# A change to a kernel

A Trainium2 kernel in raw Bass. Each change is traced through the code before it is run; then its result is given, and at the end why.

## The inputs

From the reference program:

~~~python
D_MODEL = 1024
BATCH = 1
SEQ = 512
DEPTH = 1
N_META = 16
FOURIER_GROUPS = 4
FOURIER_GROUP_DIM = 128
FOURIER_WIDTH = FOURIER_GROUPS * FOURIER_GROUP_DIM
CONV_HEADS = 8
CONV_HEAD_DIM = 64
CONV_WIDTH = CONV_HEADS * CONV_HEAD_DIM
CONV_TAPS = 3
N_BRANCHES = 2
D_FF = 2816
RMS_EPS = 1e-6
IN_COLS = FOURIER_WIDTH + 3 * CONV_WIDTH + N_BRANCHES * D_MODEL
DILATED_PATTERNS = ((128, 1), (512, 4), (2048, 16))
N_GROUPS = len(DILATED_PATTERNS)
HEADS_PER_GROUP = 4
N_HEADS_A = N_GROUPS * HEADS_PER_GROUP
HEAD_DIM = 128
QKV_WIDTH = N_HEADS_A * HEAD_DIM
ATTN_OUT = HEADS_PER_GROUP * HEAD_DIM
CONV_DIM = D_MODEL
CONV_WIDTH_2 = 31
FFN_CONV_WIDTH = 3
N_BUCKETS = 32
MAX_DISTANCE = 2048
IN_WIDTH = 3 * QKV_WIDTH + 2 * CONV_DIM + 2 * D_MODEL
LN_EPS = 1e-5
NEG_INF = -1e30
_drawn_inputs = setup_inputs
def setup_inputs(seed=0):
    out = dict(first_inputs(seed))
    for name, value in second_inputs(seed + 1).items():
        if name != "x":
            out[name + "_2"] = value
    return out
def setup_inputs(seed=0):
    import zlib
    import numpy as np
    out = dict(_drawn_inputs(seed))
    spreads = {}
    factors = {'b_gates': 8.0,
     'conv_b_mix': 7.19,
     'g_mix_post': 3.018,
     'g_ffn_pre': 2.872,
     'conv_b_ffn': 5.981,
     'g_ffn_post': 14.79,
     'b_gate_2': 38.48,
     'conv_ln_b_2': 55.926,
     'ffn_conv_b_2': 23.197,
     'rel_bias_2': 3.258,
     'conv_dw_b_2': 31.187,
     'conv_ln_g_2': 23.206,
     'norm_mix_pre_2': 4.672,
     'norm_mix_post_2': 17.342,
     'norm_ffn_pre_2': 4.257,
     'norm_ffn_post_2': 19.8}
    for name, (base, spread) in spreads.items():
        noise = np.random.default_rng([zlib.crc32(name.encode()), seed]).standard_normal(out[name].shape)
        drawn = base * np.exp(spread * noise) if base else spread * noise
        out[name] = __import__('jax').numpy.asarray(drawn.astype(out[name].dtype))
    for name, factor in factors.items():
        out[name] = (out[name] * factor).astype(out[name].dtype)
    return out
~~~

## The kernel

This version passes the check below. Parts that the changes do not touch are left out, as marked.

~~~python
from contextlib import ExitStack
import numpy as np
import concourse.bass as bass
from concourse import mybir
P = 128
D = 1024
KD = D // P
SEQ = 512
N_META = 16
L1 = N_META + SEQ
CUT = 12
N1 = L1 - CUT
# ... lines 13 to 23 left out
QB = SEQ // P
TAPS = 31
# ... lines 26 to 40 left out
for _name, _dc, _dt, _dg in PHASES:
    C0[_name], T0[_name], G0[_name] = _c, _t, _g
# ... lines 43 to 51 left out
for _name, _w in VECS:
    VCOL[_name] = _n
# ... lines 54 to 57 left out
for _name, _w in (("h1", 8), ("yb", 4), ("yf", 4), ("merged", 8), ("h1f", 16), ("f1", KFF), ("x2", 16), ("h2", 8),
                  ("attn", HEADS), ("silu", 8), ("mixed", 8), ("h2f", 16), ("f2", KFF)):
    _n += _w
    READY[_name] = _n
SQ = {}
_n = 0
for _name, _w in (("post1", 12), ("post1f", 10), ("ln", 8), ("post2", 12), ("post2f", 10)):
    SQ[_name] = _n
# ... lines 66 to 68 left out
UPDATE_AT = {"post1": 0, "post1f": 16, "post2": 32, "post2f": 48}
HALF_TILES = {"post1": (4, 5, 6, 7), "post1f": (6, 7), "post2": (4, 5, 6, 7), "post2f": (6, 7)}
HALF_AT = {"post1": 0, "post1f": 4, "post2": 6, "post2f": 10}
REMOVED_AFTER = {4: {-1: 0, 1: 1, 3: 2, 5: 3}, 2: {-1: 0, 5: 1}}
ADDED_AFTER = {4: {-1: 0, 2: 1, 3: 2, 5: 3}, 2: {-1: 0, 5: 1}}
NORMS = {"pre1": (L1 // 6, 6), "post1": (N1 // 6, 3), "pre1f": (N1 // 6, 6), "post1f": (P, 2), "pre2": (P, QB),
         "ln": (P, QB), "post2": (P, 2), "pre2f": (P, QB), "post2f": (P, 2)}
NTH = {}
# ... lines 77 to 82 stand in the diff
GATES_FROM = 36
ATT_AT = (10, 20, 30, 40)
R = 4
TILE_BANK = [n % 4 if n < GATES_FROM else (2, 3, 0)[n % 3] for n in range(SLOTS)]
FREE_AT = [max([m + 1 for m in range(n) if TILE_BANK[m] == TILE_BANK[n]], default=n - 3) for n in range(SLOTS)]
LR = SEQ // R
NAT_AT = (3 * 256, 0, 256, 512)
RES_AT = 3 * 256 + P
# ... lines 91 to 94 left out
def in_slot(n):
    for kind, starts, count in (("v", V_FROM, QB), ("qk", QK_FROM, 2 * NG)):
        for i, first in enumerate(starts):
            if first <= n < first + count:
                return kind, i, n - first
# ... lines 100 to 117 left out
STAT = 4
SUMS_AT = 496
SLOTS_W = 4
PAIRS_OF = {"u": (0, 3, 1, 0), "up1": (0, 3, 1, 0, 3, 1, 2, 0, 3, 1, 2, 3),
# ... lines 122 to 126 left out
def two_block_kernel(nc, x_in, w_in, vec_in, dftc_in, dftp_in, onehot_in, rel_in, out):
# ... lines 128 to 132 left out
    with ExitStack() as ctx:
        def sem(name):
            return ctx.enter_context(nc.semaphore(name))
        at = [(nc.sbuf_base + 511) // 512 * 512]
        def put(name, shape, dt=F32, offset=None):
            size = int(np.prod(shape[1:])) * 4
            if offset is None:
                offset = at[0]
                at[0] += (size + 31) // 32 * 32
            assert offset + size <= nc.sbuf_usable_end, (name, offset + size)
            return nc.alloc_sbuf_tensor_at(name, list(shape), dt, offset=offset)
        raw_at = at[0]
# ... lines 145 to 147 left out
        x_at = at[0]
# ... lines 149 to 152 left out
        ones = put("ones", [P, P])
        ident = put("ident", [P, P])
        sq = put("sq", [P, 2, L1])
        acc = put("acc", [P, L1])
        rstd = put("rstd", [P, L1])
        tmp = put("tmp", [P, 2, L1])
        work_at = at[0]
        work = put("work", [P, 4, L1])
        stage = put("stage", [P, 2, 544])
        small = put("small", [P, 16])
        peaks = put("peaks", [P, 8])
        head_stats = put("head_stats", [P, 2, 8, 2])
        heads_m, heads_l = head_stats[:, :, :, 0], head_stats[:, :, :, 1]
        lowest = put("lowest", [P, 8])
        shares = put("shares", [P, 2, 8])
# ... lines 168 to 175 stand in the diff
        b_at = o
        b_g = put("b_g", [P, KF, N1], offset=o)
        o += KF * N1 * 4
# ... lines 179 to 228 left out
        bias = put("bias", [P, 512], offset=o)
# ... lines 230 to 232 left out
        ps = ctx.enter_context(nc.psum_tensor("ps", [P, 8, 512], F32))
# ... lines 234 to 255 left out
        root_ready = sem("root_ready")
        inv_ready = sem("inv_ready")
        spread_ready = sem("spread_ready")
        rstd_ready = sem("rstd_ready")
        res_ready = sem("res_ready")
# ... lines 261 to 266 left out
        set_up = sem("set_up")
        vstep = sem("vstep")
# ... lines 269 to 305 left out
        def tile_psum(pair, two):
            return ps[:, 2 * pair:2 * pair + 2, 0:H1] if two else ps[:, pair, :]
        def stat(name, h=None):
            w, blocks = NORMS[name]
# ... lines 310 to 315 stand in the diff
            return max(i - 1, 0) * P, (i + 1) * P
        def turn_blocks(t):
            out, at_ = [], 0
            for kind, i in TURNS[t]:
# ... lines 320 to 324 left out
                for n, (g, kb, src) in enumerate(pairs):
                    out.append((kind, i, g, kb, src, at_, n == 0, n == len(pairs) - 1))
                    at_ += P
# ... lines 328 to 334 left out
        def _(sp):
# ... lines 336 to 346 left out
            for h in range(2):
                for k in range(KD):
                    if h and k < TAIL_POOL:
                        sp.wait_ge(tail_added, k + 1)
                    else:
                        sp.wait_ge(res_ready, UPDATE_AT["post2f"] + (KD - TAIL_POOL if h else 0) + k + 1)
# ... lines 353 to 357 left out
        def _(pool):
            pool.memset(ones[:, :], 1.0).then_inc(set_up, 1)
            pool.memset(ident[:, :], 0.0).then_inc(set_up, 1)
            pool.memset(folded[:, :, :, :], 0.0).then_inc(set_up, 1)
            pool.memset(cin1[:, :, 0:1], 0.0).then_inc(set_up, 1)
            pool.memset(cin1[:, :, N1 + 1:N1 + 2], 0.0).then_inc(set_up, 1)
            pool.memset(stage[:, :, N1:N1 + 2], 0.0).then_inc(set_up, 1)
            pool.memset(small[:, 2:3], RMS_EPS).then_inc(set_up, 1)
            pool.memset(small[:, 3:4], LN_EPS).then_inc(set_up, 1)
# ... lines 367 to 374 stand in the diff
            pool.wait_ge(bias_copied, NG)
            for g in range(NG):
                pool.dma_start(bias_dram[g * HEADS:(g + 1) * HEADS, :],
                               bias_rows[g * HEADS:(g + 1) * HEADS, g, :]).then_inc(bias_stored, 16)
# ... lines 379 to 387 left out
            def load_bias(j):
                for g in range(NG):
                    c0, c1 = ((0, 256), (256, 384), (384, 512))[g]
                    pool.dma_start(
                        bias[:, c0:c1],
# ... lines 393 to 414 left out
        def _(pe):
            def three_passes(pair, slot, w_at, k, operand, spans, start, stop):
                hi_part, lo_part = operand
                cols = slice(w_at * P, (w_at + 1) * P)
                for n, (w, xx) in enumerate(((whi, hi_part), (whi, lo_part), (wlo, hi_part))):
                    for h, (a, b) in enumerate(spans):
                        bank = 2 * pair + h if len(spans) == 2 else pair
# ... lines 422 to 424 left out
            def half_passes(bank, at_, slot, w_at, k, operand, span, start, stop):
                hi_part, lo_part = operand
                a, b = span
                cols = slice(w_at * P, (w_at + 1) * P)
# ... lines 429 to 443 left out
            def norm_tiles(phase, operand, spans, ready, norm, lags=(0, 0, 0)):
# ... lines 445 to 459 left out
                sum_channels(norm)
                for n in range(len(lags), len(pairs)):
                    before = [m for m in range(n) if pairs[m] == pairs[n]]
                    one_piece_tile(phase, n, n % 4, pairs[n], before[-1] + 1 if before else 0, operand, spans,
                                   (lambda: spread_inverse(norm)) if n == 3 else None)
            def halved_tiles(phase, norm, steps, operand, spans, banks, free):
                for h in range(2):
                    at = 0
                    for n, kts, k0, t, first, final in steps:
                        if h == 0:
                            pe.wait_ge(w_split, C0[phase] + n + 1)
                        if (h, t) in free:
                            pe.wait_ge(*free[h, t])
# ... lines 473 to 480 stand in the diff
                                               first and k == 0, final and k == kts - 1)
                            at += 1
                        if h == 1:
                            last.then_inc(w_used, 1)
                        elif final:
                            last.then_inc(half_done, 1)
            def norm_tiles_by_halves(phase, operand, spans, ready, post, pre, row):
                pairs = PAIRS_OF[phase]
                def three(p, k, h):
                    bank, at_ = (2 * pairs[p] + h, 0) if phase == "up1" else (pairs[p], h * SEQ // 2)
                    return half_passes(bank, at_, p, k, k, operand, spans[h], k == 0, k == KD - 1)
# ... lines 492 to 507 left out
                spread_inverse(post, 1)
# ... lines 509 to 556 left out
            def down_tiles(dn, post, f_name):
# ... lines 558 to 578 left out
                steps = [(20, 6, 2 * KD, 0, False, True), (21, KD, 0, 1, True, False), (22, KD, KD, 1, False, False),
                         (23, 6, 2 * KD, 1, False, True)]
                halved_tiles(dn, post, steps, (fh, fl), half2, banks, {})
# ... lines 582 to 586 left out
            def sum_channels(name, h=None):
                w, blocks = NORMS[name]
                bank, first = (stat_bank(name), 0) if h is None else (STAT + h, h * blocks)
                if name in SQP:
                    pe.wait_ge(sqp_used, SQP[name] + KD)
                elif h is None:
# ... lines 593 to 602 stand in the diff
                pe.wait_ge(sq_used, 2 + SQ[name] + KD + 1)
                for b in range(blocks):
                    pe.matmul(ps[0:w, b, SUMS_AT:SUMS_AT + 1], acc[:, (blocks + b) * w:(blocks + b + 1) * w],
                              ones[:, 0:1], start=True, stop=False)
            def last_sums(name):
                w, blocks = NORMS[name]
                n = SQ[name] + KD + 1
                pe.wait_ge(sq_ready, n + 1)
                for b in range(blocks):
                    last = pe.matmul(ps[0:w, b, SUMS_AT:SUMS_AT + 1], sq[:, n % 2, b * w:(b + 1) * w],
                                     ones[:, 0:1], start=False, stop=True)
# ... lines 614 to 626 stand in the diff
                for a in range(2):
                    pe.wait_ge(tile_read, tile + (T0[phase] + a - 3))
                    last = product(pair + a, slot, 4 * a, 4, 0, operand, spans, True, True)
                last.then_inc(w_used, 1)
            def ffn(up, dn, operand, row, halves_, h_name, f_name, before, norm, after):
                norm_tiles_by_halves(up, operand, halves_, READY[h_name] - 2 * KD, before, norm, row)
                tiles_after_norm(up, 2 * KFF, operand, row)
# ... lines 634 to 638 left out
            half2 = [(0, SEQ // 2), (SEQ // 2, SEQ)]
            def spread_bias(g):
                for h in range(2):
                    last = pe.matmul(ps[0:NG * HEADS, 4 + 2 * (g % 2) + h, 0:BIAS_W // 2], rel[:, :],
                                     onehot[:, g, h * BIAS_W // 2:(h + 1) * BIAS_W // 2], start=True, stop=True)
                last.then_inc(bias_sums, 1)
            pe.wait_ge(set_up, 10)
            norm_tiles("u", (xh, xl), all1, 0, "pre1", (0, 2, 4))
            def channel_dft(p):
                half = P // 2
                if p:
                    pe.wait_ge(dft_rows_read, p)
                for r in range(RT):
                    for h in range(2):
                        even, odd = (folded[:, part, 2 * p + h, r * ROWS:(r + 1) * ROWS] for part in range(2))
                        both = ps[0:ROWS, STAT + r, 0:2 * P].rearrange("p (q h c) -> p h q c", q=2, h=2)[:, h]
                        pe.matmul(both, even, dftc[:, 0:P].rearrange("p (q c) -> p q c", q=2), start=True, stop=True)
                        c0 = 2 * P + half * h
                        last = pe.matmul(ps[0:ROWS, STAT + r, c0:c0 + half], odd, dftc[:, P:P + half],
                                         start=True, stop=True)
                last.then_inc(dft_rows, 1)
            def row_dft(p):
                pe.wait_ge(dft_rows_read, p + 1)
                for q, bank in enumerate((0, 1, 2 + p)):
                    if p and q < 2:
                        pe.wait_ge(dft_even, q + 1)
                    for r in range(RT):
                        last = pe.matmul(ps[:, bank, 0:HALF1], pa[p][0:ROWS, r, q, :], dftp[0:ROWS, r, q // 2, :],
# ... lines 667 to 728 left out
            def nat_scores(j):
# ... lines 730 to 732 left out
                for i in range(QB):
                    k0, k1 = nat_keys(i)
                    bank, at_ = 4 + NAT_AT[i] // SEQ, NAT_AT[i] % SEQ
# ... lines 736 to 738 left out
            def res_scores(j):
                if j:
                    pe.wait_ge(operand_ready, READY["h2"] + j)
                for r in range(R):
                    for g in (1, 2):
                        at_ = 256 * (r % 2) + P * (g - 1)
# ... lines 745 to 775 left out
            for n in range(SLOTS):
# ... lines 777 to 784 left out
                if n == MEAN_AT:
                    pe.wait_ge(mean_sum, 1)
                    pe.matmul(ps[:, MEAN_BANK, :], ones[:, :], acc[:, 0:SEQ], start=True, stop=True) \
                      .then_inc(mean_ready, 1)
                kind, i, at = in_slot(n)
                if kind == "v":
                    value_piece(n, i, at, lambda: mid_tile(n))
# ... lines 792 to 803 left out
            ffn("up2", "down2", (xh2, xl2), row2, half2, "h2f", "f2", "post2", "pre2f", "post2f")
            last_sums("post2f")
            spread_inverse("post2f", 1)
        @block.scalar
        def _(act):
# ... lines 809 to 813 left out
                act.wait_ge(w_used, n + (C0[phase] + 1))
            def square(n, src, dst):
                act.wait_ge(sq_used, n + 1)
                act.activation(dst, src, ACT.Square).then_inc(sq_ready, 1)
# ... lines 818 to 828 stand in the diff
                    act.activation(halves(rstd[:, 0:w * blocks]), stat(name), ACT.Copy).then_inc(rstd_ready, 1)
            def unscaled(phase, n, width):
                piece_used(phase, n)
                dst = ut[:, n, :] if phase == "u" else stage[:, n, 0:width] if n < 2 else tmp[:, n - 2, 0:width]
                pair = PAIRS_OF[phase][n]
                act.activation(halves(dst), ps[:, 2 * pair:2 * pair + 2, 0:width // 2], ACT.Identity) \
# ... lines 835 to 855 left out
            def cut_input():
                for k in range(KD):
                    act.wait_ge(x_landed[k], 16)
                    act.activation(xh[:, k, :], res[:, k, :], ACT.Identity, scale=vec("g_mix_pre", k)).then_inc(x_hi, 1)
# ... lines 860 to 863 left out
            def half_tile(post, t, h, bank, dst, gain):
# ... lines 865 to 867 left out
                w, blocks = NORMS[post]
# ... lines 869 to 871 left out
                act.activation(dst[:, t, h * w * blocks:(h + 1) * w * blocks], ps[:, bank, 0:w * blocks], ACT.Identity,
                               scale=vec(gain, t)).then_inc(tile_read if h else half_read, 1)
            def cut_by_halves(post, pre, phase, func, gain, a, second_half, dst):
# ... lines 875 to 877 left out
                for h in range(2):
                    for k in range(-1, KD):
                        if k >= 0:
                            if k == 0 and h == 0 and pre == "pre2":
                                act.wait_ge(w_used, C0["down1"] + 22)
                            act.wait_ge(res_ready, UPDATE_AT[post] + KD * h + k + 1)
                            act.activation(dst(k)[:, h * w:(h + 1) * w], res[:, k, a + h * w:a + (h + 1) * w],
                                           ACT.Identity, scale=vec(gain, k)).then_inc(x_hi, 1)
# ... lines 886 to 894 left out
            def staged(phase, n, slot, src, dst, func=ACT.Identity):
                act.wait_ge(stage_free, n + (G0[phase] + 1))
                act.activation(dst, src, func).then_inc(tile_read, 1)
# ... lines 898 to 957 left out
            def bias_row(g):
                act.wait_ge(bias_sums, g + 1)
                p0 = 4 + 2 * (g % 2)
                act.activation(bias_rows[:, g, :].rearrange("p (h n) -> p h n", h=2),
                               ps[0:NG * HEADS, p0:p0 + 2, 0:BIAS_W // 2], ACT.Copy).then_inc(bias_copied, 1)
# ... lines 963 to 986 left out
            for g in range(KF):
                p, q = g // 2, g % 2
                act.wait_ge(dft_done, 3 * p + q + 1)
                act.activation(tmp[:, p, q * HALF1:(q + 1) * HALF1], ps[:, q, 0:HALF1], ACT.Copy).then_inc(dft_even, 1)
# ... lines 991 to 1006 left out
            for it in range(KD):
# ... lines 1008 to 1010 left out
                act.activation(xh2[:, it, :], tmp[:, 0, 0:SEQ], ACT.Copy).then_inc(h_hi, 1)
# ... lines 1012 to 1015 left out
            def conv_out(m):
                act.wait_ge(taps_done, m + 1)
                act.activation(cin2[:, m, 0:SEQ], work[:, m % 2, 0:SEQ], ACT.Identity,
                               bias=vec("conv_dw_b_2", m)).then_inc(conv_ready, 1)
            def exps(j, kind):
                act.wait_ge(max_ready, 2 * j + kind + 1)
                for i in range(QB):
                    src = RES_AT + 256 * i if kind else NAT_AT[i]
                    width = 256 if kind or i else P
                    c = 4 * kind + i
                    act.activation(probs[:, src:src + width], probs[:, src:src + width], ACT.Exp,
                                   bias=heads_m[:, 0, c:c + 1], accum_out=heads_l[:, 0, c:c + 1]) \
# ... lines 1028 to 1031 left out
            def normalised(j, kind):
                act.wait_ge(factor_ready, j + 1)
                for i in range(QB):
                    src = RES_AT + 256 * i if kind else NAT_AT[i]
                    width = 256 if kind or i else P
                    c = 4 * kind + i
                    ins = act.activation(probs[:, src:src + width], probs[:, src:src + width], ACT.Identity,
                                         scale=factor[:, 0, c:c + 1])
                ins.then_inc(probs_ready, 1)
            def turned_probs(j, t):
# ... lines 1042 to 1045 left out
                act.activation(pt[:, t % 2, 0:width], ps[:, 4 + t % 2, 0:width], ACT.Copy).then_inc(pt_ready, 1)
            def attention_hi(j):
                act.wait_ge(pv_done, 4 * (j + 1))
                act.activation(ath[:, j, :], ps[:, 7, :], ACT.Copy).then_inc(attn_hi, 1)
            def silu(m):
                act.wait_ge(ln_ready, m + 1)
                act.activation(cin2[:, m, 0:SEQ], cin2[:, m, 0:SEQ], ACT.Silu,
                               bias=vec("conv_ln_b_2", m)).then_inc(silu_ready, 1)
# ... lines 1054 to 1056 left out
            for n in range(SLOTS):
                kind, i, at = in_slot(n)
# ... lines 1059 to 1073 left out
                else:
                    act.activation(gates2[:, at, :], tile_psum(TILE_BANK[n], False), ACT.Sigmoid,
                                   bias=vec("b_gate_2", at)) \
# ... lines 1077 to 1123 left out
            act.wait_ge(sums_ready, NTH["post2f", 1])
            act.activation(roots[:, 0, 0:2], ps[:, 0:2, SUMS_AT], ACT.Sqrt, bias=small[:, 2:3], scale=1.0 / D) \
               .then_inc(root_ready, 1)
        @block.vector
        def _(dve):
            steps = [0, 0]
            def step(instruction):
                instruction.then_inc(vstep, 1)
                steps[1] += 1
            def after_step():
                dve.wait_ge(vstep, steps[0] + steps[1])
            def loop(turns, per, body, first=0):
                total = steps[0] + steps[1]
                with dve.Fori(first, turns) as it:
                    steps[0], steps[1] = it * per + (total - first * per), 0
                    body(it)
                    assert steps[1] == per, (steps[1], per)
                steps[0], steps[1] = total + (turns - first) * per, 0
            def w_to_lo(phase, turn, n):
                slot = n % SLOTS_W
                dve.wait_ge(w_hi, turn * SLOTS_W + (C0[phase] + n + 1))
                dve.tensor_tensor(wlo[:, slot, :], raw[:, slot, :], whi[:, slot, :].bitcast(F32),
                                  ALU.subtract).then_inc(w_split, 1)
            def start_sum(width):
                step(dve.memset(acc[:, 0:width], 0.0))
                after_step()
            def add_squares(n, width, slot):
                dve.wait_ge(sq_ready, n + 1)
                dve.wait_ge(sq_used, n + 2)
                dve.tensor_tensor(acc[:, 0:width], acc[:, 0:width], sq[:, slot, 0:width], ALU.add) \
                   .then_inc(sq_used, 1)
            def add_half(post, i, h):
                tiles = HALF_TILES[post]
                n = SQ[post] + tiles[0] + len(tiles) * h + i
                w = NORMS[post][0] * NORMS[post][1]
                dve.wait_ge(sq_ready, n + 1)
                dve.wait_ge(sq_used, n + 2)
                dve.tensor_tensor(acc[:, h * w:(h + 1) * w], acc[:, h * w:(h + 1) * w], sq[:, n % 2, 0:w], ALU.add) \
                   .then_inc(sq_used, 1)
# ... lines 1163 to 1174 stand in the diff
                                         in1=hi_part.bitcast(F32), op0=ALU.mult, op1=ALU.subtract) \
                   .then_inc(operand_ready, 1)
            def inverse_of_res(phase, name, width):
                for k in range(1, KD):
                    dve.wait_ge(sqp_ready, SQP[name] + k + 1)
                    if k == 1:
                        dve.tensor_tensor(acc[:, 0:width], sq[:, 0, 0:width], sq[:, 1, 0:width], ALU.add) \
                           .then_inc(sqp_used, 2)
                    else:
                        dve.wait_ge(sqp_used, SQP[name] + k)
                        dve.tensor_tensor(acc[:, 0:width], acc[:, 0:width], sq[:, k % 2, 0:width], ALU.add) \
                           .then_inc(sqp_used, 1)
                if phase != "u":
                    w_to_lo(phase, 0, 4)
                inverse(name)
                w_to_lo(phase, 0, 4 if phase == "u" else 5)
            def updated(post, k, h, src, a):
                w = NORMS[post][0] * NORMS[post][1]
                done = UPDATE_AT[post] + KD * h + k
# ... lines 1194 to 1200 stand in the diff
            def update_by_halves(post, pre, phase, src, a, gain, hi_part, lo_part):
                w = NORMS[post][0] * NORMS[post][1]
                after = ADDED_AFTER[len(HALF_TILES[post])]
                def lower(k, h):
                    c0, c1 = h * w, (h + 1) * w
                    cut_lo(CUT_AT[pre] + KD * h + k + 1, k, gain, a + c0, a + c1, hi_part(k)[:, c0:c1],
                           lo_part(k)[:, c0:c1])
                inverse(post, 0)
# ... lines 1209 to 1215 stand in the diff
                            lower(k - 1, h)
                        if h == 0 and k in (3, 4):
                            w_to_lo(phase, 0, k - 3)
# ... lines 1219 to 1226 left out
            def scaled(phase, n, slot, dst):
                dve.wait_ge(w_used, n + (C0[phase] + 1))
                dve.tensor_tensor(dst, tile_psum(slot, False), rstd[:, 0:SEQ], ALU.mult).then_inc(tile_read, 1)
            def scaled1(phase, n, slot, dst, by):
                dve.wait_ge(w_used, n + (C0[phase] + 1))
                dve.tensor_tensor(halves(dst), tile_psum(slot, True), halves(by), ALU.mult).then_inc(tile_read, 1)
            def two_taps_more(dst, src, at_, width, w, tile, tiles, last):
                step(dve.scalar_tensor_tensor(out=dst, in0=src(at_, width), scalar=vec(w, tile), in1=dst,
                                              op0=ALU.mult, op1=ALU.add))
                after_step()
                last(dve.scalar_tensor_tensor(out=dst, in0=src(at_ + 2, width), scalar=vec(w, tile + 2 * tiles),
                                              in1=dst, op0=ALU.mult, op1=ALU.add))
            def ffn(up, dn, off, w, b, name, f_name):
                def for_gelu(instruction):
                    instruction.then_inc(a_ready, 1)
                def two_pairs(it):
                    it_n = 4 * it if isinstance(it, int) else len(PAIRS_OF[up])
                    for h in range(2):
                        dve.wait_ge(operand_ready, it * 2 + (READY[f_name] - KFF + h))
                        for s in range(2):
                            n = 2 * h + s
                            if up == "up1" and it_n + n < BY_ACT[up]:
                                dve.wait_ge(tile_read, T0[up] + n + 1)
                                src = (tmp if h else stage)[:, s, 0:N1]
                                step(dve.tensor_tensor(stage[:, s, 0:N1], src, rstd[:, 0:N1], ALU.mult))
                                after_step()
# ... lines 1253 to 1255 left out
                            else:
                                bank = PAIRS_OF[up][it_n + n] if it_n + n < len(PAIRS_OF[up]) else n
# ... lines 1258 to 1263 left out
                            row = work[:, 2 * s, 0:SEQ]
                            m = it * 2 + h
                            step(dve.tensor_scalar(row, stage[:, s, off + 1:off + 1 + SEQ],
                                                   vec(w, m + (s * KFF + 2 * KFF)), vec(b, m + s * KFF),
                                                   ALU.mult, ALU.add))
                            after_step()
                            two_taps_more(row, lambda a, n: stage[:, s, a:a + n], off, SEQ, w, m + s * KFF, 2 * KFF,
                                          for_gelu if s == 0 else step)
                        dve.wait_ge(gelu_ready, it * 2 + (h + 1 + KFF * (up == "up2")))
                        after_step()
                        step(dve.tensor_tensor(work[:, 3, 0:SEQ], work[:, 1, 0:SEQ], work[:, 2, 0:SEQ], ALU.mult))
                        after_step()
# ... lines 1276 to 1278 left out
                        after_step()
                        dve.tensor_tensor(f_lo, work[:, 3, 0:SEQ], f_hi.bitcast(F32), ALU.subtract) \
                           .then_inc(operand_ready, 1)
                dve.wait_ge(rstd_ready, 2 if up == "up1" else 5)
                first = len(PAIRS_OF[up]) // 4
                for it in range(first):
                    two_pairs(it)
                loop(KFF // 2, 14, two_pairs, first)
# ... lines 1287 to 1297 left out
            for n, free in enumerate((stage_free, stage_free, sq_used, sq_used, gate_used, gate_used)):
                dve.memset(small[:, 6 + n:7 + n], 0.0).then_inc(free, 1)
            dve.wait_ge(gain_landed, 16)
            for k in range(KD):
                dve.wait_ge(x_landed[k], 16)
                cut_lo(k + 1, k, "g_mix_pre", 0, L1, xh[:, k, :], xl[:, k, :])
                if k % 2 == 0:
# ... lines 1305 to 1311 stand in the diff
            for n in range(KF):
                if n < BY_ACT["u"]:
                    dve.wait_ge(tile_read, n + 1)
                    step(dve.tensor_tensor(ut[:, n, :], ut[:, n, :], rstd[:, 0:L1], ALU.mult))
                    after_step()
                else:
                    pair = PAIRS_OF["u"][n]
                    dve.wait_ge(w_used, n + 1)
                    dve.tensor_tensor(halves(ut[:, n, :]), ps[:, 2 * pair:2 * pair + 2, 0:HALF1],
                                      halves(rstd[:, 0:L1]), ALU.mult).then_inc(tile_read, 1)
# ... lines 1322 to 1325 left out
                step(dve.tensor_tensor(folded[:, 0, n, 1:HALF1], ahead, behind, ALU.add))
                step(dve.tensor_tensor(folded[:, 1, n, 1:HALF1], ahead, behind, ALU.subtract))
                step(dve.tensor_copy(folded[:, 0, n, 0:HALF1 + 1:HALF1], ut[:, n, 0:HALF1 + 1:HALF1]))
            after_step()
            for phase in ("c", "v", "b"):
                for n in range(KF):
                    row = cin1[:, n, 1:N1 + 1]
                    if phase == "c":
                        scaled1(phase, n, (3, 1, 0, 1)[n], row, acc[:, 0:N1])
                    elif phase == "v":
                        dve.wait_ge(tile_read, T0["v"])
                        scaled1(phase, n, n % 2, row, row)
# ... lines 1338 to 1345 left out
            def short_conv(it):
                src = cin1[:, ds(it, 1), :].rearrange("p a n -> p (a n)")
# ... lines 1348 to 1367 left out
            for g in range(KF):
# ... lines 1369 to 1371 left out
                even, odd, row = tmp[:, p, q * HALF1:(q + 1) * HALF1], ps[:, 2 + p, 0:HALF1], work[:, 1 + g % 2, 0:N1]
# ... lines 1373 to 1382 left out
            def merge(phase, name, at_, n, slot, gates, first_at, width, off, hi_part, lo_part):
                dve.wait_ge(tile_read, at_ + (T0[phase] + 1))
                dve.wait_ge(stage_free, at_ + (G0[phase] + 2))
                first = gates[:, ds(n + first_at, 1), :].rearrange("p a n -> p (a n)")
# ... lines 1387 to 1389 left out
                dve.wait_ge(stage_free, at_ + (G0[phase] + 3))
# ... lines 1391 to 1397 left out
            def first_branch(phase, at_, n, slot, gates, width, off):
                dve.wait_ge(tile_read, at_ + (T0[phase] + 1))
                gate = gates[:, ds(n, 1), :].rearrange("p a n -> p (a n)")
                dve.tensor_tensor(gate, gate, stage[:, slot, off:off + width], ALU.mult).then_inc(stage_free, 1)
# ... lines 1402 to 1433 left out
            def tap(n):
                m, t = n // TAPS, n % TAPS
                dst = work[:, m % 2, 0:SEQ]
                src = cin2[:, m, t:t + SEQ]
# ... lines 1438 to 1451 left out
            def glu(it):
                row = cin2[:, ds(it, 1), TAPS - 1:TAPS - 1 + SEQ].rearrange("p a n -> p (a n)")
# ... lines 1454 to 1457 left out
                dve.scalar_tensor_tensor(out=tmp[:, 0, 0:SEQ],
                                         in0=res[:, ds(it, 1), N_META:L1].rearrange("p a n -> p (a n)"),
                                         scalar=vec("norm_mix_pre_2", it), in1=rstd[:, 0:SEQ],
                                         op0=ALU.mult, op1=ALU.mult).then_inc(h_ready, 1)
# ... lines 1462 to 1484 left out
            def nat_biased(j):
# ... lines 1486 to 1498 left out
                dve.tensor_scalar(heads_m[:, 0, 0:4], peaks[:, 0:4], -1.0, None, ALU.mult).then_inc(max_ready, 1)
            def res_biased(j):
# ... lines 1501 to 1509 left out
                dve.tensor_scalar(heads_m[:, 0, 4:8], peaks[:, 4:8], -1.0, None, ALU.mult).then_inc(max_ready, 1)
            def shift(j):
# ... lines 1512 to 1514 left out
                dve.tensor_tensor(shares[:, :, :],
                                  lowest[:, :].rearrange("p (o c) -> p o c", o=1).broadcast_to([P, 2, 8]),
                                  heads_m[:, :, :], ALU.subtract).then_inc(shift_ready, 1)
            def share_factors(j):
# ... lines 1519 to 1525 left out
                dve.tensor_tensor(factor[:, 0, :], shares[:, 0, :], factor[:, 1, :], ALU.mult).then_inc(factor_ready, 1)
# ... lines 1527 to 1544 left out
            def layer_norm(m):
                dve.scalar_tensor_tensor(out=cin2[:, m, 0:SEQ], in0=cin2[:, m, 0:SEQ],
                                         scalar=vec("conv_ln_g_2", m), in1=rstd[:, 0:SEQ],
                                         op0=ALU.mult, op1=ALU.mult).then_inc(ln_ready, 1)
            start_sum(SEQ)
            for n in range(SLOTS):
# ... lines 1551 to 1580 left out
                if n == MEAN_AT - 1:
                    dve.wait_ge(mean_ready, 1)
                    step(dve.tensor_scalar(tmp[:, 0, 0:SEQ], ps[:, MEAN_BANK, :], 1.0 / D, None, ALU.mult))
# ... lines 1584 to 1610 left out
            update_by_halves("post2", "pre2f", "up2", mix2, N_META, "norm_ffn_pre_2", lambda k: xh2[:, k, :],
                             lambda k: xl2[:, k, :])
            inverse_of_res("up2", "pre2f", SEQ)
# ... lines 1614 to 1624 stand in the diff
                                  stat("post2f", 1).rearrange("p (o n) -> p o n", o=1).broadcast_to([P, 2, SEQ // 2]),
                                  ALU.mult).then_inc(update_ready, 2)
            for k in range(TAIL_POOL, KD):
                dve.wait_ge(update_ready, k + 1)
                cols = res[:, k, N_META + c0:L1]
                dve.tensor_tensor(cols, cols, down[:, k, c0:SEQ], ALU.add).then_inc(res_ready, 1)
def _weight_tiles(w, first=0, count=None):
    k, m = w.shape
    t = w.reshape(k // P, P, m // P, P).transpose(2, 1, 0, 3)
    return t[first:first + (count or m // P)]
def _whole(w, first=0, count=None):
    return _weight_tiles(w, first, count).reshape(-1, P, PIECE)
# ... lines 1637 to 1651 left out
def _heads(w):
    t = _whole(w, 0, 2 * NG * HEADS).reshape(2 * NG, HEADS, P, PIECE)
    def values(tiles):
        cols = np.concatenate([w[:, n * P:(n + 1) * P] for n in tiles], axis=1)
        return cols.reshape(KD // 2, 2, P, SEQ).transpose(0, 2, 1, 3).reshape(-1, P, PIECE)
# ... lines 1657 to 1725 left out
~~~

## The check

Each version is built for the chip and then run in the instruction-level simulator with its race detector on. The run must end, and the outputs must be finite and agree with the reference within bounds. A version can fail by a data race, a semaphore race, a deadlock, NaN or inf, wrong values, a read of memory that it has not written, or a refusal by the build. The simulator fills memory that was never written with NaN and refuses most reads of bytes that still belong to an earlier tile.

## Change 1, to the kernel above

~~~diff
--- before.py
+++ after.py
@@ -77,6 +77,10 @@
 for _name in NORMS:
     for _h in (0, 1) if _name.startswith("post") else (None,):
         NTH[_name, _h] = len(NTH) + 1
+SPREAD = {}
+for _name, _h in NTH:
+    if _h != 0:
+        SPREAD[_name, _h] = len(SPREAD) + 1
 SLOTS = 9 * HEADS + 16
 V_FROM = (0, 10, 26)
 QK_FROM = (4, 14, 20, 30)
@@ -168,8 +172,6 @@
         weights = put("weights", [P, 2, 8])
         factor = put("factor", [P, 2, 8])
         roots = put("roots", [P, 2, 8])
-        inv = put("inv", [P, 2, 8], F32R)
-        ident_r = put("ident_r", [P, P], F32R)
         big = (at[0] + 511) // 512 * 512
         gates1 = put("gates1", [P, 16, N1], offset=big)
         o = big + 16 * N1 * 4
@@ -310,6 +312,8 @@
             if h is not None:
                 return ps[:, STAT + h, 0:w * blocks]
             return ps[:, stat_bank(name), :] if blocks == QB else ps[:, STAT:STAT + 2, 0:w * blocks // 2]
+        def first_rstd(name):
+            return rstd[:, 0:NORMS[name][0] * NORMS[name][1]]
         def stat_bank(name):
             return MEAN_BANK if name == "ln" else STAT
         def nat_keys(i):
@@ -367,8 +371,6 @@
             pool.wait_ge(set_up, 2)
             pool.affine_select(out=ident[:, :], in_=ident[:, :], compare_op=ALU.not_equal, fill=1.0, base=0,
                                pattern=[[-1, P]], channel_multiplier=1).then_inc(set_up, 1)
-            pool.wait_ge(set_up, 9)
-            pool.tensor_copy(ident_r[:, :], ident[:, :]).then_inc(set_up, 1)
             pool.wait_ge(x_landed[KD - 1], 16)
             pool.dma_start(onehot[:, :, :], onehot_in).then_inc(onehot_landed, 16)
             pool.dma_start(rel[:, :], rel_in).then_inc(onehot_landed, 16)
@@ -473,8 +475,6 @@
                         for k in range(kts):
                             if h == 1 and at == 4:
                                 sum_channels(norm, 0)
-                            if h == 1 and at == 7:
-                                spread_inverse(norm, 0)
                             if norm == "post2f" and h == 1 and at == 21:
                                 first_sums(norm)
                             last = half_passes(banks[h][t], 0, n % 4, k, k0 + k, operand, spans[h],
@@ -593,10 +593,13 @@
                     pe.wait_ge(sq_used, 2 + SQ[name] + KD)
                 else:
                     pe.wait_ge(sq_used, 2 + SQ[name] + KD + len(HALF_TILES[name]) * h)
-                for b in range(blocks):
-                    at_ = SUMS_AT + b
-                    last = pe.matmul(ps[0:w, bank, at_:at_ + 1], acc[:, (first + b) * w:(first + b + 1) * w],
-                                     ones[:, 0:1], start=True, stop=True)
+                if h == 0:
+                    last = pe.matmul(ps[:, STAT, 0:w * blocks], ones[:, :], acc[:, 0:w * blocks], start=True, stop=True)
+                else:
+                    for b in range(blocks):
+                        at_ = SUMS_AT + b
+                        last = pe.matmul(ps[0:w, bank, at_:at_ + 1], acc[:, (first + b) * w:(first + b + 1) * w],
+                                         ones[:, 0:1], start=True, stop=True)
                 last.then_inc(sums_ready, 1)
             def first_sums(name):
                 w, blocks = NORMS[name]
@@ -614,13 +617,12 @@
                 last.then_inc(sums_ready, 1)
             def spread_inverse(name, h=None):
                 w, blocks = NORMS[name]
-                pe.wait_ge(inv_ready, NTH[name, h])
+                pe.wait_ge(inv_ready, SPREAD[name, h])
                 for b in range(blocks):
                     bank, at_ = (STAT + h, b * w) if h is not None else \
                         (stat_bank(name), b * w) if blocks == QB else (STAT + b // 3, b % 3 * w)
-                    for part in range(2):
-                        last = pe.matmul(ps[:, bank, at_:at_ + w], inv[0:w, part, b:b + 1].broadcast_to([w, P]),
-                                         ident_r[0:w, 0:w], start=(part == 0), stop=(part == 1))
+                    last = pe.matmul(ps[:, bank, at_:at_ + w], roots[0:w, 1, b:b + 1].broadcast_to([w, P]),
+                                     ident[0:w, 0:w], start=True, stop=True)
                 last.then_inc(spread_ready, 1)
             def half_piece_tiles(phase, piece, slot, tile, pair, operand, spans):
                 pe.wait_ge(w_split, piece + (C0[phase] + 1))
@@ -818,11 +820,15 @@
             def root(name, h=None, eps=2):
                 w, blocks = NORMS[name]
                 act.wait_ge(sums_ready, NTH[name, h])
+                if h == 0:
+                    act.activation(first_rstd(name), ps[:, STAT, 0:w * blocks], ACT.Sqrt, bias=small[:, eps:eps + 1],
+                                   scale=1.0 / D).then_inc(root_ready, 1)
+                    return
                 act.activation(roots[0:w, 0, 0:blocks], ps[0:w, stat_bank(name) + (h or 0), SUMS_AT:SUMS_AT + blocks], ACT.Sqrt,
                                bias=small[0:w, eps:eps + 1], scale=1.0 / D).then_inc(root_ready, 1)
             def keep_rstd(name):
                 w, blocks = NORMS[name]
-                act.wait_ge(spread_ready, NTH[name, None])
+                act.wait_ge(spread_ready, SPREAD[name, None])
                 if blocks == QB:
                     act.activation(rstd[:, 0:SEQ], stat(name), ACT.Copy).then_inc(rstd_ready, 1)
                 else:
@@ -1163,12 +1169,10 @@
             def inverse(name, h=None):
                 w, blocks = NORMS[name]
                 dve.wait_ge(root_ready, NTH[name, h])
-                step(dve.reciprocal(roots[0:w, 1, 0:blocks], roots[0:w, 0, 0:blocks]))
-                after_step()
-                step(dve.tensor_copy(inv[0:w, 0, 0:blocks], roots[0:w, 1, 0:blocks]))
-                after_step()
-                dve.tensor_tensor(inv[0:w, 1, 0:blocks], roots[0:w, 1, 0:blocks], inv[0:w, 0, 0:blocks].bitcast(F32),
-                                  ALU.subtract).then_inc(inv_ready, 1)
+                if h == 0:
+                    step(dve.reciprocal(first_rstd(name), first_rstd(name)))
+                else:
+                    dve.reciprocal(roots[0:w, 1, 0:blocks], roots[0:w, 0, 0:blocks]).then_inc(inv_ready, 1)
             def cut_lo(n, k, gain, a, b, hi_part, lo_part):
                 dve.wait_ge(x_hi, n)
                 dve.scalar_tensor_tensor(out=lo_part, in0=res[:, k, a:b], scalar=vec(gain, k),
@@ -1194,7 +1198,8 @@
                 if done - 1 > UPDATE_AT[post]:
                     dve.wait_ge(res_ready, done - 1)
                 row = tmp[:, k % 2, 0:w]
-                step(dve.tensor_tensor(row, src[:, k, h * w:(h + 1) * w], stat(post, h), ALU.mult))
+                step(dve.tensor_tensor(row, src[:, k, h * w:(h + 1) * w], stat(post, h) if h else first_rstd(post),
+                                       ALU.mult))
                 after_step()
                 cols = res[:, k, a + h * w:a + (h + 1) * w]
                 dve.tensor_tensor(cols, cols, row, ALU.add).then_inc(res_ready, 1)
@@ -1209,7 +1214,10 @@
                 for h in range(2):
                     if h == 0:
                         add_half(post, after[-1], 1)
-                    dve.wait_ge(spread_ready, NTH[post, h])
+                    if h:
+                        dve.wait_ge(spread_ready, SPREAD[post, h])
+                    else:
+                        after_step()
                     for k in range(KD):
                         updated(post, k, h, src, a)
                         if k:
@@ -1305,7 +1313,7 @@
                     w_to_lo("u", 0, k // 2)
             inverse_of_res("u", "pre1", L1)
             dve.wait_ge(vec_landed, 16)
-            dve.wait_ge(set_up, 10)
+            dve.wait_ge(set_up, 9)
             dve.wait_ge(rstd_ready, 1)
             kept = rstd[:, CUT:L1]
             step(dve.tensor_tensor(acc[:, 0:N1], kept, kept, ALU.mult))
@@ -1614,11 +1622,11 @@
             ffn("up2", "down2", 0, "ffn_conv_w_2", "ffn_conv_b_2", "post2f", "f2")
             inverse("post2f", 0)
             add_half("post2f", 0, 1)
-            dve.wait_ge(spread_ready, NTH["post2f", 0])
+            after_step()
             for k in range(KD):
                 updated("post2f", k, 0, down, N_META)
             inverse("post2f", 1)
-            dve.wait_ge(spread_ready, NTH["post2f", 1])
+            dve.wait_ge(spread_ready, SPREAD["post2f", 1])
             c0 = SEQ // 2
             for k in range(0, KD, 2):
                 dve.tensor_tensor(down[:, k:k + 2, c0:SEQ], down[:, k:k + 2, c0:SEQ],
~~~

### Trace

1. The diff, in order.
- A table `SPREAD` numbers the norms with `_h != 0`.
- SBUF tensors `inv` and `ident_r` go.
- A helper `first_rstd` names `rstd[:, 0:w*blocks]`.
- Pool loses `pool.wait_ge(set_up, 9)` and the `tensor_copy` into `ident_r`. That copy may carry a `set_up` increment.
- `halved_tiles` loses `spread_inverse(norm, 0)`.
- `sum_channels` with h == 0 becomes one ones-matmul into bank `STAT`.
- `spread_inverse` reads `roots[.., 1, ..]` and `ident` in one matmul, waiting on `SPREAD`.
- `root` with h == 0 writes `rstd`, and `keep_rstd` waits on `SPREAD`.
- `inverse` takes a reciprocal in place for h == 0, else one reciprocal that increments `inv_ready`.
- `updated` reads `first_rstd` for h == 0.
- `update_by_halves` and the tail wait on `vstep` for the first half.
- The DVE `set_up` wait falls from 10 to 9.

2. The numbering. `NTH` gives pre1 1, post1 2 and 3, pre1f 4, post1f 5 and 6, pre2 7, ln 8, post2 9 and 10, pre2f 11, post2f 12 and 13. `SPREAD` gives pre1 1, post1 h=1 2, pre1f 3, post1f h=1 4, pre2 5, ln 6, post2 h=1 7, pre2f 8, post2f h=1 9. `inv_ready` now rises only in the `else` branch of `inverse`, and `spread_ready` only in `spread_inverse`. Both therefore count to 9 in that order. `sums_ready` and `root_ready` still rise for h == 0, so their `NTH` waits keep 13 values. This closes for the printed calls.

3. First-half shapes. For post1, w = 516 // 6 = 86 and blocks = 3, so 258 columns. `acc[:, 0:258]` through the 128 by 128 ones yields [128, 258] fp32, which is 1032 bytes in one 2 KiB bank. For post2, 2 * 128 = 256 columns. Each element is the channel total on every partition, so Sqrt with `scale=1.0 / D` and a reciprocal give the same factor that the spread used to deliver. The values agree.

4. Does the new matmul overwrite something in bank `STAT`? Its columns 0:258 are where the old first-half spread landed, in the same bank, though the old one came at piece 7 and the new one comes at piece 4. The old sums already wrote columns 496 on in this bank at piece 4, so ownership of the bank began at that point. Later h == 1 sums go to `STAT + 1`. The last readers of columns 0:258 before piece 4 are partly in unprinted lines, so this is a mild doubt and no finding.

5. First-half chain. PE increments `sums_ready`; ACT waits `NTH[name, 0]`, reads PSUM and writes `rstd`; DVE waits `root_ready` at the same number, takes the reciprocal and calls `step`. `update_by_halves` then runs `add_half` and `after_step()`, which waits for the full `vstep` count before `updated` reads `rstd`. The Trainium skill warns that the DVE drain does not make a same-engine read safe; the `vstep` wait supplies the needed order. That link closes.

6. Does the ACT write of `rstd` hit an old reader? For post1 the earlier readers include DVE multiplies of the u, c, v and b tiles, whose products feed the mixing that precedes the post1 sums. For post1f, the `ffn` on DVE reads `rstd[:, 0:N1]` at each scaling, and the down half needs the products of those turns through `operand_ready`. PE reaches piece 4 of the second half only after consuming them. The order is transitive through these printed lines as far as shown.

7. The spread operands. `roots[0:w, 1, b:b+1]` is fp32 and `ident` is fp32, both in SBUF. `ident` is written by the Pool memset and then `affine_select`, so PE needs the increment from that select. Which wait gives it?

8. Count `set_up` on Pool. The memsets are `ones` 1, `ident` 2, `folded` 3, `cin1` column 0 4, `cin1` last column 5, `stage` 6, `small[:, 2:3]` 7 and `small[:, 3:4]` 8. Then `affine_select(...).then_inc(set_up, 1)` makes 9. The old code went on with `pool.wait_ge(set_up, 9)` and `pool.tensor_copy(ident_r[:, :], ident[:, :]).then_inc(set_up, 1)`, making 10. The hunk covers lines 367 to 374 completely, so no increment hides between these lines. After the change Pool's total is 9.

9. Who waits? DVE's wait is lowered: `dve.wait_ge(set_up, 9)`, which 9 increments meet. On PE the printed kernel has `pe.wait_ge(set_up, 10)` directly before `norm_tiles("u", (xh, xl), all1, 0, "pre1", (0, 2, 4))`. It stands after `spread_bias`. The PE hunks end with the one around `half_piece_tiles`, and the next hunk is in ACT's `root`. No hunk touches that line, so it still asks for 10.

10. Could another engine add a tenth increment in a left-out line? The old Pool wait for 9 stood ahead of a copy that reads `ident`, so 9 had to mean that all nine Pool writes, the select included, were done. An extra increment from elsewhere would have let that wait pass before the select finished. The old PE and DVE waits at 10 covered `ident_r` on the same footing. The change's own DVE edit, 10 to 9, agrees with a total of 9. The value never reaches 10.

11. Following the stop. PE is held before the first "u" tile. No `w_used` of phase "u" and no pre1 `sums_ready` is raised. ACT in `unscaled` waits for `w_used` 1, DVE in `inverse("pre1")` waits for `root_ready` 1, and the w_hi pieces beyond the four slots wait for `w_used`. Output stores on SP wait for `res_ready`. No engine can free PE. Work before that point includes loads, cuts of x and squares of `res`, which this diff leaves alone, so nothing there is newly exposed.

12. Weighing. The bank `STAT` question of step 4 would arise far later and is only possible. The unmet PE wait is certain on every schedule and comes at the kernel's start. The forecast is a hang with PE waiting for `set_up` to reach 10 while it rests at 9.

Verdict before the run: it deadlocks (chance of passing: 3 in 100).

### Result

The version deadlocked.

~~~text
DeadlockException: Deadlock detected!
simulate(): machine quiescent with 15 timeline(s) still parked — deadlock:
  The program has branches, so an instruction said to be still to come may never run.
  Core 0: PE is stuck at I-305 (EventSemaphore, just before kernel.py:424): set_up (Sem140) is 9 and must be >= 10. Everything found on this core that adds to it ha
~~~

## Trying a fix

Steps 8 to 10 found this fault: `PE` parked with `set_up (Sem140) is 9 and must be >= 10` is `pe.wait_ge(set_up, 10)`, left behind when the `ident_r` copy took the tenth increment away. The message breaks off at "ha". The repair must lower that wait to 9.

~~~diff
--- before.py
+++ after.py
@@ -645,5 +645,5 @@
                                      onehot[:, g, h * BIAS_W // 2:(h + 1) * BIAS_W // 2], start=True, stop=True)
                 last.then_inc(bias_sums, 1)
-            pe.wait_ge(set_up, 10)
+            pe.wait_ge(set_up, 9)
             norm_tiles("u", (xh, xl), all1, 0, "pre1", (0, 2, 4))
             def channel_dft(p):
~~~

Nine counts all remaining Pool setup writes, `affine_select` into `ident` included, so PE is released and its later reads of `ones` and `ident` stay ordered. No other printed wait asks for 10. The new risk is what the early stop hid: the first-half sums now fill columns 0:258 of bank `STAT` at piece 4, and left-out lines may still wait by `NTH`. The `sq_used` wait likely covers earlier readers of that bank. Chance of passing: 82 in 100.

The patched version passed the check.

The run confirms that with the PE wait at 9 nothing parks and the values agree; the patched version was not run on a chip. It cures the stop and leaves the change's aim as it was, and no other printed `set_up` wait needs mending. The forecast's doubts over bank `STAT` and `NTH` waits, and its guess that the `sq_used` wait covers earlier readers of that bank, rest on left-out lines. The pass shows no fault there, without proving each hunk alone. Its "piece 4" is the test `at == 4`: `at` rises once per `k`, so it counts calls of `half_passes`, not weight pieces.

## Why change 1 failed

The rule comes from the code: a `wait_ge` passes only if the increments on its semaphore can add up to its value. Before the change, the tenth increment came from the copy into `ident_r` and met PE's wait.

A chip would be harmed too, though that is not run: the Trainium skill's page on debugging hangs lists an unsatisfiable semaphore wait as a cause of a hang.

The trace in hindsight. Steps 8 and 9 decided it. Step 10 is too strong in "An extra increment from elsewhere would have let that wait pass before the select finished": an increment ordered after that wait, or after the increments that it counted, would have been safe for that wait. The message settles the count, since `set_up` rests at 9.

Step 6 is false in "DVE multiplies of the u, c, v and b tiles" as readers of `rstd`: c multiplies by `acc[:, 0:N1]`, and v by `row`, a slice of `cin1`. The b case is left out. Step 6 also passes over the product of `kept`, which reads `rstd`, and does not treat post2 and post2f; its "at each scaling" for post1f rests partly on left-out lines.

Steps 4 and 6 call the values 4 and 7 of `at` pieces. They count calls of `half_passes`; the printed `steps` of `down_tiles` hold only four pieces.

Step 4 is too broad in "Later h == 1 sums go to `STAT + 1`". For post2f, `first_sums` and `last_sums` write `ps[0:w, b, SUMS_AT:SUMS_AT + 1]`, in banks 0 and 1. This does not bear on the stop.

Step 6 rested on left-out lines for the order before post1, and step 4 likewise for the earlier readers of bank `STAT`. The failing run stops before either. The patched version keeps the new `STAT` matmul and the `rstd` write, and the simulator met no fault there; that settles nothing about a chip.

To carry over. When a change removes an instruction that increments a semaphore, recount the remaining increments and compare every engine's wait on that semaphore with the new total, not just the waits that the diff edits.
